# A change to a kernel

A Trainium2 kernel in Tile for eight cores. Each change is traced through the code before it is run; then its result is given, and at the end why.

## The inputs

From the reference program:

~~~python
D_MODEL = 1024
BATCH = 1
SEQ = 256
DEPTH = 4
HEAD_DIM = 64
N_HEADS = D_MODEL // HEAD_DIM
D_FF = 2816
NORM_EPS = 1e-6
N_MIXERS = 3
REL_BUCKETS = 32
REL_MAX_DIST = 1024
QBLK = 128
A_KV_HEADS = 2
A_WINDOW = 128
B_KV_GROUPS = 4
CMP_LEN = 32
CMP_STRIDE = 16
CMP_HIDDEN = 256
SLC_BLK = 64
SLC_TOPK = 16
B_WINDOW = 512
B_QCHUNK = 128
MOBA_BLK = 256
MOBA_TOPK = 3
MOBA_QCHUNK = 64
NEG = -1e30
TINY = 1e-30
A_IN = N_HEADS * HEAD_DIM + 2 * A_KV_HEADS * HEAD_DIM
B_IN = N_HEADS * HEAD_DIM + 6 * B_KV_GROUPS * HEAD_DIM + 3 * N_HEADS
C_IN = 3 * N_HEADS * HEAD_DIM
N_A_LAYERS = (DEPTH + 2) // 3
N_B_LAYERS = (DEPTH + 1) // 3
N_C_LAYERS = DEPTH // 3
kernel_name = "hybrid_swa_nsa_moba_macaron"
_drawn_inputs = setup_float32
def setup_float32(seed: int = 0) -> dict:
    key = jax.random.key(0)
    ks = jax.random.split(key, 16)
    f32 = jnp.float32
    hd = N_HEADS * HEAD_DIM
    def nrm(k, shape, fan_in):
        return jax.random.normal(k, shape, f32) * fan_in ** -0.5
    return {
        "x": jax.random.normal(ks[0], (BATCH, SEQ, D_MODEL), f32),
        "rel_bias": 0.5 * jax.random.normal(ks[1], (REL_BUCKETS, N_HEADS), f32),
        "norm_g": 1.0 + 0.05 * jax.random.normal(ks[2], (DEPTH, 6, D_MODEL), f32),
        "ffn_w_in": nrm(ks[3], (DEPTH, 2, D_MODEL, 2 * D_FF), D_MODEL),
        "ffn_w_out": nrm(ks[4], (DEPTH, 2, D_FF, D_MODEL), D_FF),
        "a_w_in": nrm(ks[5], (N_A_LAYERS, D_MODEL, A_IN), D_MODEL),
        "a_w_out": nrm(ks[6], (N_A_LAYERS, hd, D_MODEL), hd),
        "a_sinks": jax.random.normal(ks[7], (N_A_LAYERS, N_HEADS), f32),
        "b_w_in": nrm(ks[8], (N_B_LAYERS, D_MODEL, B_IN), D_MODEL),
        "b_w_out": nrm(ks[9], (N_B_LAYERS, hd, D_MODEL), hd),
        "b_cmp_pos": 0.5 * jax.random.normal(ks[10], (N_B_LAYERS, 2, CMP_LEN, HEAD_DIM), f32),
        "b_cmp_w1": nrm(ks[11], (N_B_LAYERS, 2, CMP_LEN * HEAD_DIM, CMP_HIDDEN), CMP_LEN * HEAD_DIM),
        "b_cmp_w2": nrm(ks[12], (N_B_LAYERS, 2, CMP_HIDDEN, HEAD_DIM), CMP_HIDDEN),
        "c_w_in": nrm(ks[13], (N_C_LAYERS, D_MODEL, C_IN), D_MODEL),
        "c_w_out": nrm(ks[14], (N_C_LAYERS, hd, D_MODEL), hd),
    }
def setup_float32(seed=0):
    import zlib
    import numpy as np
    out = dict(_drawn_inputs(seed))
    spreads = {}
    factors = {}
    for name, (base, spread) in spreads.items():
        noise = np.random.default_rng([zlib.crc32(name.encode()), seed]).standard_normal(out[name].shape)
        drawn = base * np.exp(spread * noise) if base else spread * noise
        out[name] = __import__('jax').numpy.asarray(drawn.astype(out[name].dtype))
    for name, factor in factors.items():
        out[name] = (out[name] * factor).astype(out[name].dtype)
    return out
def setup_inputs():
    return {k: jnp.asarray(v).astype(jnp.bfloat16) for k, v in setup_float32(0).items()}
~~~

## The kernel

This version passes the check below. Parts that the changes do not touch are left out, as marked.

~~~python
import numpy as np
import ml_dtypes
import concourse.bass as bass
import concourse.tile as tile
from concourse import mybir
BF = mybir.dt.bfloat16
F32 = mybir.dt.float32
I32 = mybir.dt.int32
ACT = mybir.ActivationFunctionType
ALU = mybir.AluOpType
AX = mybir.AxisListType
GROUPS = [list(range(8))]
NEG = -1e30
EPS = 1e-6
D = 1024
# ... lines 16 to 22 stand in the diff
]
def input_shard_spec():
    return {}
def _bucket_of(dist):
    b = 0
    for start, bucket in BUCKET_STARTS:
        if dist >= start:
            b = bucket
    return b
def _constants():
    ident = np.eye(128, dtype=np.float32)
    flip = np.eye(128, dtype=np.float32)[::-1].copy()
    onehot = np.zeros((128, 768), dtype=np.float32)
    for variant, window in ((0, 128), (1, 512)):
        for n in range(383):
            dist = n - 127
            col = variant * 384 + n
            if dist < 0 or dist >= window:
                onehot[32, col] = NEG
            else:
                onehot[_bucket_of(dist), col] = 1.0
    cmp_mask = np.zeros((128, 32), dtype=np.float32)
    for half in range(2):
        for q in range(128):
# ... lines 47 to 53 stand in the diff
        self.loaded = {}
        self.queue = []
    def sync_dep(self, later, earlier):
        self.tc.add_manual_dep(
            later.ins,
            earlier.ins.name,
            mybir.DependencyInfo(mybir.DependencyClass.Sync, mybir.DependencyReason.DATA),
            reason="paced load",
        )
    def plan_weights(self):
        ins, pid, W = self.ins, self.pid, self.wpool
        def ffn(i, w):
            t_in = W.tile([128, 8, 2, FC], BF, name="w_in", tag="w_in", bufs=3)
            t_out = W.tile([128, 3, D], BF, name="w_out", tag="w_out", bufs=3)
            src = ins["ffn_w_in"][i, w].rearrange("(k p) (u f) -> p k u f", p=128, u=2)
            srco = ins["ffn_w_out"][i, w]
            jobs = []
            for k in range(8):
                jobs.append((t_in[:, k], src[:, k, :, bass.ds(pid * FC, FC)], 128 * 2 * FC * 2))
            for t in range(3):
                m = min(128, FC - t * 128)
                jobs.append((t_out[0:m, t, :], srco[bass.ds(pid * FC + t * 128, m), :], m * D * 2))
            return (t_in, t_out), jobs
        def wo(name, j):
            t = W.tile([128, D], BF, name="w_mix_out", tag="w_mix_out", bufs=2)
            return t, [(t[:], ins[name][j, bass.ds(pid * 128, 128), :], 128 * D * 2)]
        def cols(t, c0, src, start, n):
            return (t[:, :, c0:c0 + n], src[:, :, bass.ds(start, n)], 1024 * n * 2)
        def mix_a(j):
            t = W.tile([128, 8, 320], BF, name="w_mix", tag="w_mix", bufs=2)
            src = ins["a_w_in"][j].rearrange("(k p) f -> p k f", p=128)
            g = self.nc.s_assert_within(pid >> 2, 0, 1) * 64
            jobs = [
                cols(t, 0, src, pid * 128, 128),
                cols(t, 128, src, g + 1024, 64),
                cols(t, 192, src, g + 1024, 64),
                cols(t, 256, src, g + 1152, 64),
            ]
            o, more = wo("a_w_out", j)
            return (t, o), jobs + more
        def mix_b():
            t = W.tile([128, 8, 776], BF, name="w_mix", tag="w_mix", bufs=2)
            src = ins["b_w_in"][0].rearrange("(k p) f -> p k f", p=128)
            g = self.nc.s_assert_within(pid >> 1, 0, 3) * 64
            jobs = [cols(t, 0, src, pid * 128, 128)]
            c = 128
            for idx in (0, 0, 1, 1, 2, 2, 4, 4, 3, 5):
                jobs.append(cols(t, c, src, g + 1024 + idx * 256, 64))
                c += 64
            jobs.append(cols(t, c, src, pid * 6 + 2560, 6))
            w1 = W.tile([128, 2, 16, 256], BF, name="w_cmp1", tag="w_cmp1", bufs=1)
            w2 = W.tile([128, 2, 2, 2, 64], BF, name="w_cmp2", tag="w_cmp2", bufs=1)
            for kv in range(2):
                s1 = ins["b_cmp_w1"][0, kv].rearrange("(i p) c -> p i c", p=128)
                for q in range(2):
                    jobs.append((w1[:, kv, q * 8:q * 8 + 8, :], s1[:, q * 8:q * 8 + 8, :], 1024 * 512))
                s2 = ins["b_cmp_w2"][0, kv].rearrange("(h p) c -> p h c", p=128)
                for dup in range(2):
                    jobs.append((w2[:, kv, :, dup, :], s2, 256 * 128))
            o, more = wo("b_w_out", 0)
            return (t, w1, w2, o), jobs + more
        def mix_c():
            t = W.tile([128, 8, 384], BF, name="w_mix", tag="w_mix", bufs=2)
            src = ins["c_w_in"][0].rearrange("(k p) f -> p k f", p=128)
            jobs = [cols(t, u * 128, src, pid * 128 + u * 1024, 128) for u in range(3)]
            o, more = wo("c_w_out", 0)
            return (t, o), jobs + more
        order = []
        for i in range(DEPTH):
            kind, j = i % 3, i // 3
            order.append((("ffn", i, 0), lambda i=i: ffn(i, 0)))
            order.append((("mix", i), [lambda j=j: mix_a(j), mix_b, mix_c][kind]))
            order.append((("ffn", i, 1), lambda i=i: ffn(i, 1)))
        self.order = order
        self.next_group = 0
    def next_job(self):
        while not self.queue:
            if self.next_group >= len(self.order):
                return None
            key, make = self.order[self.next_group]
# ... lines 134 to 137 left out
        return self.queue.pop(0)
    def pump(self, nbytes, after=None, stop_after=None):
        while nbytes > 0:
            job = self.next_job()
            if job is None:
                return
            key, (dst, src, size) = job
            d = self.nc.sync.dma_start(out=dst, in_=src)
            if after is not None:
                self.sync_dep(d, after)
            nbytes -= size
    def weights(self, key):
        while key not in self.loaded or any(k == key for k, _ in self.queue):
            self.pump(1)
        return self.loaded[key]
    def sem(self):
        s = self.cc.sems[self.sem_i]
        self.sem_i += 1
        return s
    def all_to_all(self, half, src):
        r = self.recv[half]
        sem = self.sem()
        inc = self.cc.remote_dma_broadcast_einops(
            r[:], src, remote_sem=sem, rearrange="R p S f -> S p R f")
        self.cc.wait_inc(sem, inc, acquire=[r[:]])
        return r
    def all_gather(self, half, src):
        g = self.hbuf[half]
        sem = self.sem()
        inc = self.cc.remote_dma_broadcast_einops(
            g[:], src, remote_sem=sem, repeat="R p f -> S p R f")
        self.cc.wait_inc(sem, inc, acquire=[g[:]])
        return g
    def hk(self, half, k):
        return self.hbuf[half][:].rearrange("p r (k t) -> p r k t", k=8)[:, :, k, :]
# ... lines 173 to 232 stand in the diff
            for k in range(8):
# ... lines 234 to 252 stand in the diff
            for u in range(2):
# ... lines 254 to 259 stand in the diff
            nc.vector.scalar_tensor_tensor(gt[0:m], th[0:m], 1.0, ps[0:m, 0, :], ALU.add, ALU.mult)
# ... lines 261 to 272 stand in the diff
            self.nc.tensor.matmul(ps[:], w[:, k, c0:c0 + 128], self.hk(half, k), start=(k == 0), stop=(k == 7))
        return ps
    def lin_N(self, half, w, c0, n):
        nc = self.nc
        ps = self.psum.tile([128, 128], F32, name="ps_n", tag="pa", bufs=3)
# ... lines 278 to 286 stand in the diff
        nk = half + 1
        lo = hd * 64
        ps = self.psum.tile([128, nk * 128], F32, name="ps_s", tag="pc", bufs=2)
        nc.tensor.matmul(ps[:], qT[lo:lo + 64, :], kT[lo:lo + 64, 0:nk * 128], start=True, stop=False,
                         skip_group_check=True)
        for kt in range(nk):
            off = (half - kt) * 128
            nc.tensor.matmul(ps[:, kt * 128:kt * 128 + 128], bias[:, hd, off:off + 128], self.flip[:],
                             start=False, stop=True, skip_group_check=True)
        return ps
    def softmax(self, ps, n, sink=None, clamp=None):
        nc, S = self.nc, self.small
        nm = S.tile([128, 1], F32, name="nm", bufs=8)
        nc.vector.tensor_reduce(nm[:], ps, AX.X, ALU.max, negate=True)
        if sink is not None:
            nc.vector.tensor_tensor(nm[:], nm[:], sink[1], ALU.min)
        if clamp is not None:
            nc.vector.tensor_scalar(nm[:], nm[:], clamp, None, ALU.min)
        p = self.work.tile([128, 256], BF, name="p_exp", bufs=6)
        den = S.tile([128, 1], F32, name="den", bufs=8)
        nc.scalar.activation(p[:, 0:n], ps, ACT.Exp, bias=nm[:], accum_out=den[:])
        if sink is not None:
            es = S.tile([128, 1], F32, name="es", bufs=8)
            nc.scalar.activation(es[:], sink[0], ACT.Exp, bias=nm[:])
            den2 = S.tile([128, 1], F32, name="den2", bufs=8)
            nc.vector.tensor_tensor(den2[:], den[:], es[:], ALU.add)
            den = den2
        return p, den
    def diag(self, scale):
        d = self.work.tile([128, 128], BF, name="diag", bufs=6)
        self.nc.vector.tensor_scalar(d[:], self.ident[:], scale, None, ALU.mult)
        return d
    def transposed(self, p, n, d):
        nc = self.nc
        nk = -(-n // 128)
        m = min(n, 128)
        ps = self.psum.tile([128, nk * 128], F32, name="ps_t", tag="pa", bufs=3)
        for kt in range(nk):
            nc.tensor.matmul(ps[0:m, kt * 128:kt * 128 + 128], p[:, kt * 128:kt * 128 + m], d[:], start=True, stop=True)
# ... lines 326 to 387 stand in the diff
        if half == 0:
            self.ks = self.kvp.tile([128, 256], BF, name="kTs", tag="kT0")
            self.kw = self.kvp.tile([128, 256], BF, name="kTw", tag="kT1")
            self.vN = self.kvp.tile([128, 2, 134], BF, name="vNb", tag="vN")
            self.c2 = [self.kvp.tile([128, 260], BF, name=f"c2_{kv}", tag=f"c2_{kv}") for kv in range(2)]
            self.hg = self.kvp.tile([128, 2, 2, 16], BF, name="hg", tag="hg")
            self.kcb = self.kvp.tile([128, 16], BF, name="kcb", tag="kcb")
            self.hbias = self.kvp.tile([128, 2, 2], F32, name="hbias", tag="hbias")
        h0 = half * 128
        for kv in range(2):
            ps = self.lin_T(half, w, 128 + kv * 128)
# ... lines 399 to 404 stand in the diff
            for kv in range(2):
                nc.vector.tensor_copy(stage[kv][:, :, 7:8], self.posT[:, kv * 16:kv * 16 + 16].unsqueeze(2))
                c2 = self.c2[kv][:, 1:129].rearrange("p (m i l) -> p i m l", m=8, i=8)
                nc.vector.tensor_copy(stage[kv][:, 0:8, 0:7], c2[:, :, 0:7, 0])
                nc.vector.tensor_copy(stage[kv][:, 8:16, 0:7], c2[:, :, 1:8, 0])
        def crhs(kv, q):
            if half == 0:
                return stage[kv][:, q, :]
# ... lines 413 to 440 stand in the diff
        hxv = hx[:].rearrange("p a b n -> p (a b) n")
        nc.vector.tensor_tensor(hxv, hps[:].rearrange("p a b n -> p (a b) n"),
                                self.hbias[:].rearrange("p a b -> p (a b)").unsqueeze(2).broadcast_to([128, 4, 8]), ALU.add)
        h2 = S.tile([128, 32], F32, name="h2")
        hxf = hx[:].rearrange("p a b n -> p (a b n)")
        nc.scalar.activation(h2[:], hxf, ACT.Square)
        nc.vector.tensor_scalar(h2[:], h2[:], 0.044715, 1.0, ALU.mult, ALU.add)
        nc.vector.tensor_tensor(h2[:], h2[:], hxf, ALU.mult)
        h3 = S.tile([128, 32], F32, name="h3")
        nc.scalar.activation(h3[:], h2[:], ACT.Tanh, scale=0.7978845608028654)
# ... lines 451 to 467 stand in the diff
            nc.tensor.matmul(ps[:, 0:nn], qT[lo:lo + 64, :], self.kcb[lo:lo + 64, 0:nn], start=True, stop=False)
# ... lines 469 to 497 stand in the diff
                nc.vector.tensor_copy(fin[:, 0:512], ps[:].rearrange("p k t -> p (k t)"))
            else:
                nc.scalar.activation(fin[:, 512:1024], ps[:].rearrange("p k t -> p (k t)"), ACT.Copy)
        sem = self.sem()
        dst = self.fin[half]
        inc = self.cc.remote_dma_broadcast_einops(dst[:], fin[:], remote_sem=sem, repeat="R p f -> S (R p) f")
        self.cc.wait_inc(sem, inc, acquire=[dst[:]])
        nc.sync.dma_start(out=self.out[0, half * 128:half * 128 + 128, :], in_=dst[:])
    def setup(self):
        nc, C, ins = self.nc, self.const, self.ins
        pid = self.pid
        xin = C.tile([32, D], BF, name="xin")
        for h in range(2):
            nc.sync.dma_start(out=xin[h * 16:h * 16 + 16, :], in_=ins["x"][0, bass.ds(pid * 16 + h * 128, 16), :])
        consts = _constants()
        cdram = nc.inline_tensor(consts.astype(ml_dtypes.bfloat16), name="k_consts")
        cst = C.tile([128, consts.shape[1]], BF, name="cst")
        nc.scalar.dma_start(out=cst[:], in_=cdram[:, :])
        self.ident = cst[:, 0:128]
        self.flip = cst[:, 128:256]
        onehot = cst[:, 256:1024]
        self.cmask = cst[:, 1024:1056]
        graw = C.tile([128, 2, 128], BF, name="graw")
        grows = ins["norm_g"].rearrange("a b (k p) -> (a b k) p", p=128)
        nc.scalar.dma_start(out=graw[:, 0, :], in_=grows[0:128, :])
# ... lines 523 to 530 stand in the diff
        sraw = C.tile([128, 2, 2], BF, name="sraw")
        for j in range(2):
            s = ins["a_sinks"][j:j + 1, bass.ds(pid * 2, 2)]
            nc.sync.dma_start(out=sraw[:, j, :], in_=s.broadcast_to([128, 2]))
        self.pump(2200000 + 600000)
        self.ident32 = C.tile([128, 128], F32, name="ident32")
        nc.vector.tensor_copy(self.ident32[:], self.ident)
        psx = self.psum.tile([128, 8, 32], BF, name="ps_x", tag="pc", bufs=2)
        for k in range(8):
            nc.tensor.transpose(psx[:, k, :], xin[:, k * 128:k * 128 + 128], self.ident[0:32, 0:32])
        self.x = []
        for h in range(2):
            xt = self.xpool.tile([128, 8, 16], F32, name="xn", tag=f"x{h}")
            nc.vector.tensor_copy(xt[:], psx[:, :, h * 16:h * 16 + 16])
            self.x.append(xt)
        psg = self.psum.tile([128, 192], BF, name="ps_g", tag="pc", bufs=2)
        nc.tensor.transpose(psg[:, 0:128], graw[:, 0, :], self.ident)
        nc.tensor.transpose(psg[:, 128:192], graw[0:64, 1, :], self.ident[0:64, 0:64])
# ... lines 549 to 555 stand in the diff
        nc.tensor.transpose(psp[:], praw[:], self.ident[0:32, 0:32])
        self.posT = C.tile([128, 32], BF, name="posT")
        nc.vector.tensor_copy(self.posT[:], psp[:])
        self.sink = C.tile([128, 2, 2], F32, name="sink")
        nc.vector.tensor_copy(self.sink[:], sraw[:])
        self.nsink = C.tile([128, 2, 2], F32, name="nsink")
        nc.vector.tensor_scalar(self.nsink[:], sraw[:], -1.0, None, ALU.mult)
        etile = C.tile([2, 768], BF, name="etile")
        for v in range(2):
            pse = self.psum.tile([2, 384], F32, name="ps_e", tag="pa", bufs=3)
            nc.tensor.matmul(pse[:], tab[:], onehot[0:33, v * 384:v * 384 + 384], start=True, stop=True)
            nc.vector.tensor_copy(etile[:, v * 384:v * 384 + 384], pse[:])
        ed = self.dpool.tile([2, 768], BF, name="ed")
        nc.scalar.dma_start(out=ed[:], in_=etile[:])
        biases = []
        for v in range(2):
            b = C.tile([128, 2, 256], BF, name=f"bias{v}")
            base = ed[:, v * 384:v * 384 + 384]
            src = bass.AP(base.tensor, base.offset, [[1, 128], [768, 2], [1, 256]])
            nc.scalar.dma_start(out=b[:], in_=src)
            biases.append(b)
        self.bias_a, self.bias_b = biases
    def run(self):
        tc, nc = self.tc, self.nc
        with (
            tc.sbuf_pool(name="const", bufs=1) as self.const,
            tc.sbuf_pool(name="weights", bufs=1) as self.wpool,
            tc.sbuf_pool(name="work", bufs=3) as self.work,
            tc.sbuf_pool(name="small", bufs=4) as self.small,
            tc.sbuf_pool(name="xs", bufs=2) as self.xpool,
            tc.sbuf_pool(name="kv", bufs=2) as self.kvp,
            tc.psum_pool(name="psum", bufs=1) as self.psum,
            tc.tile_pool(name="dram", bufs=1, space=bass.MemoryType.DRAM) as self.dpool,
        ):
            self.recv = [self.const.tile([128, 8, 128], BF, name=f"recv{h}") for h in range(2)]
            self.hbuf = [self.const.tile([128, 8, 128], BF, name=f"hbuf{h}") for h in range(2)]
            self.fin = [self.const.tile([128, D], BF, name=f"fin{h}") for h in range(2)]
            self.pid = nc.sync.partition_id()
            self.plan_weights()
            steps = []
            for i in range(DEPTH):
                steps.append(("ffn", i, 0, (i, 2)))
                steps.append(("mix", i, None, (i, 4)))
                steps.append(("ffn", i, 1, (i + 1, 0) if i + 1 < DEPTH else None))
            shared = [t[:] for t in self.recv + self.hbuf + self.fin]
# ... lines 601 to 611 stand in the diff
~~~

## The check

Each version is built for the chip and then run in the instruction-level simulator with its race detector on. The run must end, and the outputs must be finite and agree with the reference within bounds. A version can fail by a data race, a semaphore race, a deadlock, NaN or inf, wrong values, a read of memory that it has not written, or a refusal by the build. The simulator fills memory that was never written with NaN and refuses most reads of bytes that still belong to an earlier tile. Tile gives a tile its slot at its first write; tiles of one tag take their slots in the order in which the code first writes them, while other ready work may be reordered; a deadlock over slots is found when the kernel is built.

## Change 1, to the kernel above

~~~diff
--- before.py
+++ after.py
@@ -16,7 +16,8 @@
 FF = 2816
 FC = FF // 8
 DEPTH = 4
-MAGIC = 1597463007.0
+MAGIC = 1597163007.0
+RC0, RC1, RC2 = 1.91755947, -1.33602820, 0.418452658
 BUCKET_STARTS = [(i, i) for i in range(17)] + [
     (21, 17), (27, 18), (35, 19), (46, 20), (59, 21), (77, 22), (99, 23),
     (128, 24), (166, 25), (216, 26),
@@ -47,7 +48,10 @@
             for n in range(15):
                 if n * 16 + 31 > half * 128 + q:
                     cmp_mask[q, half * 16 + n] = NEG
-    return np.concatenate([ident, flip, onehot, cmp_mask], axis=1)
+    eps = np.zeros((128, 128), dtype=np.float32)
+    eps[0] = float(np.float32(EPS).astype(ml_dtypes.bfloat16))
+    eps[1] = EPS - eps[0]
+    return np.concatenate([ident, flip, onehot, cmp_mask, eps], axis=1)
 class _Kernel:
     def __init__(self, tc, ins, out):
         self.tc, self.nc, self.ins, self.out = tc, tc.nc, ins, out
@@ -173,60 +177,73 @@
     def gain(self, tbl, i, j):
         c = (i * 6 + j) * 8
         return tbl[:, c:c + 8].unsqueeze(2).broadcast_to([128, 8, 16])
-    def rstd(self, sq, inv):
-        nc = self.nc
+    def rstd(self, sq, mean, yg):
+        nc, S = self.nc, self.small
         ms = self.psum.tile([128, 512], F32, name="ps_ms", tag="pm", bufs=1)
+        nc.tensor.matmul(ms[:, 0:16], self.eps_rows, self.ones_rows[:], start=True, stop=False)
         for k in range(8):
-            nc.tensor.matmul(ms[:, 0:16], self.ones[:], sq[:, k, :], start=(k == 0), stop=(k == 7))
-        S = self.small
-        v = S.tile([128, 16], F32, name="v")
-        nc.vector.tensor_scalar(v[:], ms[:, 0:16], inv, EPS, ALU.mult, ALU.add)
+            nc.tensor.matmul(ms[:, 0:16], mean[:], sq[:, k, :], start=False, stop=(k == 7))
+        v = ms[:, 0:16]
         y = S.tile([128, 16], F32, name="y0")
-        nc.vector.tensor_scalar(y[:].bitcast(I32), v[:].bitcast(I32), -0.5, MAGIC, ALU.mult, ALU.add)
-        for it in range(2):
-            a = S.tile([128, 16], F32, name=f"na{it}")
-            nc.vector.tensor_tensor(a[:], y[:], y[:], ALU.mult)
-            b = S.tile([128, 16], F32, name=f"nb{it}")
-            nc.vector.scalar_tensor_tensor(b[:], a[:], -0.5, v[:], ALU.mult, ALU.mult)
-            y2 = S.tile([128, 16], F32, name=f"ny{it}")
-            nc.vector.scalar_tensor_tensor(y2[:], b[:], 1.5, y[:], ALU.add, ALU.mult)
-            y = y2
-        return y[:].unsqueeze(1).broadcast_to([128, 8, 16])
-    def norm_and_gather(self, half, i, j):
+        nc.vector.tensor_scalar(y[:].bitcast(I32), v.bitcast(I32), -0.5, MAGIC, ALU.mult, ALU.add)
+        a = S.tile([128, 16], F32, name="na")
+        nc.vector.tensor_tensor(a[:], y[:], y[:], ALU.mult)
+        w = S.tile([128, 16], F32, name="nw")
+        nc.vector.tensor_tensor(w[:], a[:], v, ALU.mult)
+        p = S.tile([128, 16], F32, name="np")
+        nc.vector.tensor_scalar(p[:], w[:], RC2, RC1, ALU.mult, ALU.add)
+        u = S.tile([128, 8, 16], F32, name="nu")
+        nc.vector.tensor_tensor(u[:], yg[:], y[:].unsqueeze(1).broadcast_to([128, 8, 16]), ALU.mult)
+        q = S.tile([128, 16], F32, name="nq")
+        nc.vector.tensor_tensor(q[:], p[:], w[:], ALU.mult)
+        return q[:].unsqueeze(1).broadcast_to([128, 8, 16]), u
+    def pre_norm(self, half, i, j):
         nc, S = self.nc, self.small
         x = self.x[half]
         sq = S.tile([128, 8, 16], BF, name="sq")
         nc.scalar.activation(sq[:], x[:], ACT.Square)
         xg = S.tile([128, 8, 16], F32, name="xg")
         nc.vector.tensor_tensor(xg[:], x[:], self.gain(self.gains, i, j), ALU.mult)
-        rs = self.rstd(sq, 1.0 / D)
+        return sq, xg
+    def norm_and_gather(self, half, sq, xg):
+        nc, S = self.nc, self.small
+        q, u = self.rstd(sq, self.mean1, xg)
         z = S.tile([128, 8, 16], BF, name="z")
-        last = nc.vector.tensor_tensor(z[:], xg[:], rs, ALU.mult)
+        nc.vector.scalar_tensor_tensor(z[:], q, RC0, u[:], ALU.add, ALU.mult)
         self.all_gather(half, z[:].rearrange("p k t -> p (k t)"))
-        self.pump(540000, after=last)
-    def post(self, half, ysb, i, j, ffn, nxt, after):
+    def tail(self, half, i, j, ffn, nxt):
         nc, S = self.nc, self.small
-        r = self.all_to_all(half, ysb[:].rearrange("p s k t -> p s (k t)"))
-        self.pump(540000, after=after)
-        ps = self.psum.tile([128, 8, 16], F32, name="ps_y", tag="py", bufs=2)
-        for s in range(8):
-            nc.tensor.matmul(ps[:].rearrange("p k t -> p (k t)"), self.ident[:], r[:, s, :],
-                             start=(s == 0), stop=(s == 7))
-        sq = S.tile([128, 8, 16], BF, name="sqy")
-        nc.scalar.activation(sq[:], ps[:], ACT.Square)
-        yg = S.tile([128, 8, 16], F32, name="yg")
-        nc.vector.tensor_tensor(yg[:], ps[:], self.gain(self.gains_q if ffn else self.gains, i, j), ALU.mult)
-        rs = self.rstd(sq, (0.25 if ffn else 1.0) / D)
-        t = S.tile([128, 8, 16], F32, name="yn")
-        nc.vector.tensor_tensor(t[:], yg[:], rs, ALU.mult)
-        xn = self.xpool.tile([128, 8, 16], F32, name="xn", tag=f"x{half}")
-        nc.vector.tensor_tensor(xn[:], t[:], self.x[half][:], ALU.add)
-        self.x[half] = xn
-        if nxt is not None:
-            self.norm_and_gather(half, *nxt)
-        else:
-            self.finish(half)
-    def project(self, half, lhs, rhs, nk):
+        st = {}
+        def total():
+            r = self.recv[half]
+            ps = self.psum.tile([128, 8, 16], F32, name="ps_y", tag="py", bufs=2)
+            for s in range(8):
+                nc.tensor.matmul(ps[:].rearrange("p k t -> p (k t)"), self.ident[:], r[:, s, :],
+                                 start=(s == 0), stop=(s == 7))
+            st["sq"] = S.tile([128, 8, 16], BF, name="sqy")
+            last = nc.scalar.activation(st["sq"][:], ps[:], ACT.Square)
+            st["yg"] = S.tile([128, 8, 16], F32, name="yg")
+            nc.vector.tensor_tensor(st["yg"][:], ps[:], self.gain(self.gains_q if ffn else self.gains, i, j), ALU.mult)
+            self.pump(600000, after=last)
+        def residual():
+            q, u = self.rstd(st["sq"], self.mean4 if ffn else self.mean1, st["yg"])
+            t = S.tile([128, 8, 16], F32, name="yn")
+            nc.vector.scalar_tensor_tensor(t[:], q, RC0, u[:], ALU.add, ALU.mult)
+            xn = self.xpool.tile([128, 8, 16], F32, name="xn", tag=f"x{half}")
+            last = nc.vector.tensor_tensor(xn[:], t[:], self.x[half][:], ALU.add)
+            self.x[half] = xn
+            if nxt is not None:
+                st["pre"] = self.pre_norm(half, *nxt)
+            self.pump(480000, after=last)
+        def send():
+            if nxt is not None:
+                self.norm_and_gather(half, *st["pre"])
+            else:
+                self.finish(half)
+        return [(0.4, total), (1.3, residual), (3.4, send)]
+    def send_partial(self, half, ysb):
+        self.all_to_all(half, ysb[:].rearrange("p s k t -> p s (k t)"))
+    def project(self, half, lhs, rhs, nk, t0):
         nc = self.nc
         banks = [self.psum.tile([128, 4, 128], F32, name="ps_c", tag="pc", bufs=2) for _ in range(2)]
         for t in range(nk):
@@ -234,19 +251,19 @@
                 nc.tensor.matmul(banks[k // 4][:, k % 4, :], lhs(t, k), rhs(t),
                                  start=(t == 0 and k % 4 == 0), stop=(t == nk - 1),
                                  skip_group_check=True)
+            yield t0 + 0.45 * (t + 1)
         ysb = self.work.tile([128, 8, 8, 16], BF, name="ysb")
         out = ysb[:].rearrange("p s k t -> p k s t")
         for b in range(2):
             src = banks[b][:].rearrange("p k (s t) -> p k s t", s=8)
-            if b == 0:
-                nc.vector.tensor_copy(out[:, 0:4], src)
-            else:
-                last = nc.scalar.activation(out[:, 4:8], src, ACT.Copy)
-        return ysb, last
-    def ffn(self, half, i, w, nxt):
+            nc.vector.tensor_copy(out[:, 4 * b:4 * b + 2], src[:, 0:2])
+            nc.scalar.activation(out[:, 4 * b + 2:4 * b + 4], src[:, 2:4], ACT.Copy)
+        self.send_partial(half, ysb)
+    def ffn(self, half, i, w):
         nc = self.nc
         w_in, w_out = self.weights(("ffn", i, w))
         aT = self.work.tile([128, 3, 128], BF, name="aT")
+        now = 0.0
         for t in range(3):
             m = min(128, FC - t * 128)
             ps = self.psum.tile([128, 2, 128], F32, name="ps_a", tag="pa", bufs=3)
@@ -254,6 +271,8 @@
                 for k in range(8):
                     nc.tensor.matmul(ps[0:m, u, :], w_in[:, k, u, t * 128:t * 128 + m], self.hk(half, k),
                                      start=(k == 0), stop=(k == 7))
+                now += 0.45
+                yield now
             th = self.work.tile([128, 128], F32, name="th")
             nc.scalar.activation(th[0:m], ps[0:m, 0, :], ACT.Tanh, scale=0.5)
             gt = self.work.tile([128, 128], F32, name="gt")
@@ -261,12 +280,11 @@
             nc.vector.tensor_tensor(aT[0:m, t, :], gt[0:m], ps[0:m, 1, :], ALU.mult)
         def rows(t):
             return min(128, FC - t * 128)
-        ysb, last = self.project(
+        yield from self.project(
             half,
             lambda t, k: w_out[0:rows(t), t, k * 128:k * 128 + 128],
             lambda t: aT[0:rows(t), t, :],
-            3)
-        self.post(half, ysb, i, 1 if w == 0 else 5, True, nxt, last)
+            3, now)
     def lin_T(self, half, w, c0):
         ps = self.psum.tile([128, 128], F32, name="ps_q", tag="pa", bufs=3)
         for k in range(8):
@@ -278,9 +296,11 @@
         for k in range(8):
             nc.tensor.matmul(ps[0:n, :], w[:, k, c0:c0 + n], self.hk(half, k), start=(k == 0), stop=(k == 7))
         vT = self.work.tile([128, 128], BF, name="vT")
-        nc.scalar.activation(vT[0:n, :], ps[0:n, :], ACT.Copy)
+        nc.vector.tensor_copy(vT[0:n, :], ps[0:n, :])
+        return vT
+    def flipped(self, vT, n):
         pt = self.psum.tile([128, 128], BF, name="ps_nt", tag="pa", bufs=3)
-        nc.tensor.transpose(pt[:, 0:n], vT[0:n, :], self.ident[0:n, 0:n])
+        self.nc.tensor.transpose(pt[:, 0:n], vT[0:n, :], self.ident[0:n, 0:n])
         return pt[:, 0:n]
     def scores(self, half, hd, qT, kT, bias):
         nc = self.nc
@@ -326,62 +346,61 @@
         pT = self.work.tile([128, 256], BF, name="pT", bufs=6)
         nc.vector.tensor_copy(pT[0:m, 0:nk * 128], ps[0:m, :])
         return pT
-    def plain_attention(self, half, qT, kT, vN, bias, sinks=None):
+    def inverse(self, den):
         nc, S = self.nc, self.small
+        rd = S.tile([128, 1], F32, name="rd", bufs=8)
+        nc.vector.tensor_scalar(rd[:], den[:], 1e-30, None, ALU.max)
+        nc.vector.reciprocal(rd[:], rd[:])
+        return rd
+    def plain_mixer(self, half, w, wo, nv, vcol, bias, sinks=None):
+        nc = self.nc
         nk = half + 1
+        if half == 0:
+            self.kT = self.kvp.tile([128, 256], BF, name="kT", tag="kT0")
+            self.vN = self.kvp.tile([128, 2, 134], BF, name="vN", tag="vN")
+        qT = self.q_evac(self.lin_T(half, w, 0))
+        yield 0.45
+        psk = self.lin_T(half, w, 128)
+        nc.vector.tensor_copy(self.kT[:, half * 128:half * 128 + 128], psk[:])
+        yield 0.9
+        vT = self.lin_N(half, w, 256, nv)
+        yield 1.35
+        sc = [self.scores(half, hd, qT, self.kT, bias) for hd in range(2)]
+        yield 1.7
+        psv = self.flipped(vT, nv)
+        nc.scalar.activation(self.vN[:, half, 0:nv], psv, ACT.Copy)
+        yield 1.8
         po = self.psum.tile([128, 128], F32, name="ps_o", tag="py", bufs=2)
-        sc = [self.scores(half, hd, qT, kT, bias) for hd in range(2)]
-        pT = []
+        pd = []
         for hd in range(2):
             sink = None if sinks is None else (sinks[0][:, hd:hd + 1], sinks[1][:, hd:hd + 1])
             p, den = self.softmax(sc[hd][:], nk * 128, sink)
-            rd = S.tile([128, 1], F32, name="rd", bufs=8)
-            nc.vector.tensor_scalar(rd[:], den[:], 1e-30, None, ALU.max)
-            nc.vector.reciprocal(rd[:], rd[:])
-            pT.append(self.transposed(p, nk * 128, self.diag(rd[:])))
+            pd.append((p, self.diag(self.inverse(den)[:])))
+        yield 3.4
+        pT = [self.transposed(pd[hd][0], nk * 128, pd[hd][1]) for hd in range(2)]
+        yield 4.0
         for hd in range(2):
             for kt in range(nk):
-                nc.tensor.matmul(po[hd * 64:hd * 64 + 64, :], vN(kt, hd), pT[hd][:, kt * 128:kt * 128 + 128],
-                                 start=(kt == 0), stop=(kt == nk - 1))
-        return po
-    def attn_out(self, half, po, wo, i, nxt):
+                nc.tensor.matmul(po[hd * 64:hd * 64 + 64, :], self.vN[:, kt, vcol(hd):vcol(hd) + 64],
+                                 pT[hd][:, kt * 128:kt * 128 + 128], start=(kt == 0), stop=(kt == nk - 1))
+        yield 4.6
+        yield from self.attn_out(half, po, wo, 4.8)
+    def attn_out(self, half, po, wo, t0):
         oT = self.work.tile([128, 128], BF, name="oT")
         self.nc.vector.tensor_copy(oT[:], po[:])
-        ysb, last = self.project(half, lambda t, k: wo[:, k * 128:k * 128 + 128], lambda t: oT[:], 1)
-        self.post(half, ysb, i, 3, False, nxt, last)
+        yield from self.project(half, lambda t, k: wo[:, k * 128:k * 128 + 128], lambda t: oT[:], 1, t0)
     def q_evac(self, ps):
         qT = self.work.tile([128, 128], BF, name="qT")
         self.nc.scalar.activation(qT[:], ps[:], ACT.Copy, scale=0.125)
         return qT
-    def mixer_a(self, half, i, nxt):
-        nc = self.nc
+    def mixer_a(self, half, i):
+        w, wo = self.weights(("mix", i))
         j = i // 3
+        return self.plain_mixer(half, w, wo, 64, lambda hd: 0, self.bias_a, (self.sink[:, j], self.nsink[:, j]))
+    def mixer_c(self, half, i):
         w, wo = self.weights(("mix", i))
-        if half == 0:
-            self.kT = self.kvp.tile([128, 256], BF, name="kTa", tag="kT0")
-            self.vN = self.kvp.tile([128, 2, 134], BF, name="vNa", tag="vN")
-        qT = self.q_evac(self.lin_T(half, w, 0))
-        psk = self.lin_T(half, w, 128)
-        nc.vector.tensor_copy(self.kT[:, half * 128:half * 128 + 128], psk[:])
-        psv = self.lin_N(half, w, 256, 64)
-        nc.scalar.activation(self.vN[:, half, 0:64], psv, ACT.Copy)
-        po = self.plain_attention(half, qT, self.kT, lambda kt, hd: self.vN[:, kt, 0:64], self.bias_a,
-                                  (self.sink[:, j], self.nsink[:, j]))
-        self.attn_out(half, po, wo, i, nxt)
-    def mixer_c(self, half, i, nxt):
-        nc = self.nc
-        w, wo = self.weights(("mix", i))
-        if half == 0:
-            self.kT = self.kvp.tile([128, 256], BF, name="kTc", tag="kT0")
-            self.vN = self.kvp.tile([128, 2, 134], BF, name="vNc", tag="vN")
-        qT = self.q_evac(self.lin_T(half, w, 0))
-        psk = self.lin_T(half, w, 128)
-        nc.vector.tensor_copy(self.kT[:, half * 128:half * 128 + 128], psk[:])
-        psv = self.lin_N(half, w, 256, 128)
-        nc.scalar.activation(self.vN[:, half, 0:128], psv, ACT.Copy)
-        po = self.plain_attention(half, qT, self.kT, lambda kt, hd: self.vN[:, kt, hd * 64:hd * 64 + 64], self.bias_b)
-        self.attn_out(half, po, wo, i, nxt)
-    def mixer_b(self, half, i, nxt):
+        return self.plain_mixer(half, w, wo, 128, lambda hd: hd * 64, self.bias_b)
+    def mixer_b(self, half, i):
         nc, S = self.nc, self.small
         w, w1, w2, wo = self.weights(("mix", i))
         nk = half + 1
@@ -399,6 +418,7 @@
             c2 = self.c2[kv]
             nc.vector.tensor_copy(c2[0:64, h0 + 1:h0 + 129], ps[0:64, :])
             nc.scalar.activation(c2[64:128, h0:h0 + 128], ps[64:128, :], ACT.Copy)
+            yield 0.45 * (kv + 1)
         nb, n0 = (7, 0) if half == 0 else (8, 7)
         if half == 0:
             stage = [self.work.tile([128, 16, 8], BF, name="cstage", bufs=2) for _ in range(2)]
@@ -413,28 +433,44 @@
             c = 16 * n0 + 2 * q + 1
             return self.c2[kv][:, c:c + 113:16]
         qT = self.q_evac(self.lin_T(half, w, 0))
+        yield 1.35
         ps = self.lin_T(half, w, 384)
         nc.vector.tensor_copy(self.ks[:, h0:h0 + 128], ps[:])
+        yield 1.8
         ps = self.lin_T(half, w, 512)
         nc.scalar.activation(self.kw[:, h0:h0 + 128], ps[:], ACT.Copy)
-        psv = self.lin_N(half, w, 640, 128)
-        nc.vector.tensor_copy(self.vN[:, half, 0:128], psv)
-        psgt = self.lin_N(half, w, 768, 6)
-        gth = S.tile([128, 6], F32, name="gth")
-        nc.scalar.activation(gth[:], psgt, ACT.Tanh, scale=0.5)
+        yield 2.25
         po = self.psum.tile([128, 128], F32, name="ps_o", tag="py", bufs=2)
         pTs = {}
-        for br, kT in ((1, self.ks), (2, self.kw)):
+        def attend(br, kT):
             for hd in range(2):
                 ps = self.scores(half, hd, qT, kT, self.bias_b)
                 p, den = self.softmax(ps[:], nk * 128)
                 pTs[hd, br] = (p, den, nk * 128)
+        attend(1, self.ks)
+        yield 2.6
+        vT = self.lin_N(half, w, 640, 128)
+        yield 3.05
+        gT = self.lin_N(half, w, 768, 6)
+        yield 3.5
+        psv = self.flipped(vT, 128)
+        nc.vector.tensor_copy(self.vN[:, half, 0:128], psv)
+        psgt = self.flipped(gT, 6)
+        gth = S.tile([128, 6], F32, name="gth")
+        nc.scalar.activation(gth[:], psgt, ACT.Tanh, scale=0.5)
+        yield 3.7
         hps = self.psum.tile([128, 2, 2, 8], F32, name="ps_h", tag="pa", bufs=3)
-        for kv in range(2):
+        def compress(kv):
             for hh in range(2):
                 for q in range(16):
                     nc.tensor.matmul(hps[:, kv, hh, :], w1[:, kv, q, hh * 128:hh * 128 + 128], crhs(kv, q),
                                      start=(q == 0), stop=(q == 15))
+        compress(0)
+        yield 5.0
+        attend(2, self.kw)
+        yield 5.4
+        compress(1)
+        yield 6.8
         if half == 0:
             nc.vector.tensor_copy(self.hbias[:], hps[:, :, :, 7])
         hx = S.tile([128, 2, 2, 8], F32, name="hx")
@@ -451,17 +487,38 @@
         nc.vector.scalar_tensor_tensor(
             self.hg[:].rearrange("p a b n -> p (a b) n")[:, :, n0:n0 + nb],
             h3[:].rearrange("p (a n) -> p a n", a=4)[:, :, 0:nb], 1.0, hxv[:, :, 0:nb], ALU.add, ALU.mult)
+        def branch(hd, br):
+            p, den, n = pTs[hd, br]
+            rd = S.tile([128, 1], F32, name="rd", bufs=8)
+            nc.vector.tensor_scalar(rd[:], den[:], 1e-30, 2.0, ALU.max, ALU.mult)
+            nc.vector.reciprocal(rd[:], rd[:])
+            gc = S.tile([128, 1], F32, name="gc", bufs=8)
+            nc.vector.scalar_tensor_tensor(gc[:], gth[:, hd * 3 + br:hd * 3 + br + 1], 1.0, rd[:], ALU.add, ALU.mult)
+            return self.transposed(p, n, self.diag(gc[:]))
+        def local(hd, br, pT):
+            for kt in range(nk):
+                nc.tensor.matmul(po[hd * 64:hd * 64 + 64, :], self.vN[:, kt, (br - 1) * 64:br * 64],
+                                 pT[:, kt * 128:kt * 128 + 128], start=(br == 1 and kt == 0), stop=False,
+                                 skip_group_check=True)
+        pT1 = [branch(hd, 1) for hd in range(2)]
+        yield 7.3
+        nn = n0 + nb
+        for hd in range(2):
+            local(hd, 1, pT1[hd])
+        yield 7.6
         pk = self.psum.tile([128, 16], F32, name="ps_kc", tag="pa", bufs=3)
         for hh in range(2):
             nc.tensor.matmul(pk[:, 0:nb], w2[:, 0, hh].rearrange("p a b -> p (a b)"), self.hg[:, 0, hh, n0:n0 + nb],
                              start=(hh == 0), stop=(hh == 1))
         nc.scalar.activation(self.kcb[:, n0:n0 + nb], pk[:, 0:nb], ACT.Copy, scale=0.5)
-        nn = n0 + nb
         pv = self.psum.tile([128, 64], F32, name="ps_vc", tag="pa", bufs=3)
         for hh in range(2):
             nc.tensor.matmul(pv[0:nn, :], self.hg[:, 1, hh, 0:nn], w2[:, 1, hh, 0, :], start=(hh == 0), stop=(hh == 1))
         vcb = self.work.tile([128, 64], BF, name="vcb")
         nc.scalar.activation(vcb[0:nn, :], pv[0:nn, :], ACT.Copy, scale=0.5)
+        yield 8.0
+        pT2 = [branch(hd, 2) for hd in range(2)]
+        yield 8.5
         for hd in range(2):
             lo = hd * 64
             ps = self.psum.tile([128, 16], F32, name="ps_sc", tag="pc", bufs=2)
@@ -469,29 +526,22 @@
             nc.tensor.matmul(ps[:, 0:nn], self.ident[:], self.cmask[:, half * 16:half * 16 + nn], start=False, stop=True)
             p, den = self.softmax(ps[:, 0:nn], nn, clamp=1e29)
             pTs[hd, 0] = (p, den, nn)
+        yield 8.8
         for hd in range(2):
-            for br in (1, 2, 0):
-                p, den, n = pTs[hd, br]
-                rd = S.tile([128, 1], F32, name="rd", bufs=8)
-                nc.vector.tensor_scalar(rd[:], den[:], 1e-30, 2.0, ALU.max, ALU.mult)
-                nc.vector.reciprocal(rd[:], rd[:])
-                gc = S.tile([128, 1], F32, name="gc", bufs=8)
-                nc.vector.scalar_tensor_tensor(gc[:], gth[:, hd * 3 + br:hd * 3 + br + 1], 1.0, rd[:], ALU.add, ALU.mult)
-                pT = self.transposed(p, n, self.diag(gc[:]))
-                if br == 0:
-                    nc.tensor.matmul(po[hd * 64:hd * 64 + 64, :], vcb[0:nn, :], pT[0:nn, 0:128], start=False, stop=True,
-                                     skip_group_check=True)
-                else:
-                    for kt in range(nk):
-                        nc.tensor.matmul(po[hd * 64:hd * 64 + 64, :], self.vN[:, kt, (br - 1) * 64:br * 64],
-                                         pT[:, kt * 128:kt * 128 + 128], start=(br == 1 and kt == 0), stop=False,
-                                         skip_group_check=True)
-        self.attn_out(half, po, wo, i, nxt)
+            local(hd, 2, pT2[hd])
+        yield 9.3
+        yield 10.0
+        for hd in range(2):
+            pT = branch(hd, 0)
+            nc.tensor.matmul(po[hd * 64:hd * 64 + 64, :], vcb[0:nn, :], pT[0:nn, 0:128], start=False, stop=True,
+                             skip_group_check=True)
+        yield 10.6
+        yield from self.attn_out(half, po, wo, 10.8)
     def finish(self, half):
         nc = self.nc
         fin = self.work.tile([16, D], BF, name="fin", bufs=2)
         for b in range(2):
-            ps = self.psum.tile([16, 4, 128], F32, name="ps_f", tag="pc", bufs=2)
+            ps = self.psum.tile([16, 4, 128], F32, name="ps_f", tag="py", bufs=2)
             for k in range(4):
                 nc.tensor.transpose(ps[:, k, :], self.x[half][:, b * 4 + k, :], self.ident32[:])
             if b == 0:
@@ -523,8 +573,13 @@
         nc.scalar.dma_start(out=graw[0:64, 1, :], in_=grows[128:192, :])
         praw = C.tile([32, 128], BF, name="praw")
         nc.scalar.dma_start(out=praw[:], in_=ins["b_cmp_pos"][0].rearrange("v (i l) d -> (v i) (l d)", l=2))
-        self.ones = C.tile([128, 128], BF, name="ones")
-        nc.vector.memset(self.ones[:], 1.0)
+        self.mean1 = C.tile([128, 128], BF, name="mean1")
+        nc.vector.memset(self.mean1[:], 1.0 / D)
+        self.mean4 = C.tile([128, 128], BF, name="mean4")
+        nc.vector.memset(self.mean4[:], 0.25 / D)
+        self.ones_rows = C.tile([2, 16], BF, name="ones_rows")
+        nc.vector.memset(self.ones_rows[:], 1.0)
+        self.eps_rows = cst[0:2, 1056:1184]
         tab = C.tile([33, 2], BF, name="tab")
         nc.vector.memset(tab[32:33, :], 1.0)
         nc.sync.dma_start(out=tab[0:32, :], in_=ins["rel_bias"][:, bass.ds(pid * 2, 2)])
@@ -549,7 +604,9 @@
         self.gains = C.tile([128, 192], F32, name="gains")
         nc.vector.tensor_copy(self.gains[:], psg[:])
         for h in range(2):
-            self.norm_and_gather(h, 0, 0)
+            self.norm_and_gather(h, *self.pre_norm(h, 0, 0))
+            if h == 0:
+                self.pump(600000)
         self.gains_q = C.tile([128, 192], F32, name="gains_q")
         nc.scalar.activation(self.gains_q[:], psg[:], ACT.Copy, scale=0.25)
         psp = self.psum.tile([128, 32], BF, name="ps_p", tag="pa", bufs=3)
@@ -601,11 +658,24 @@
             self.sem_i = 0
             with tc.collective(replica_groups=GROUPS, shared_outs=shared, sems=50) as self.cc:
                 self.setup()
-                for kind, i, w, nxt in steps:
-                    for half in range(2):
-                        if kind == "ffn":
-                            self.ffn(half, i, w, nxt)
-                        else:
-                            (self.mixer_a, self.mixer_b, self.mixer_c)[i % 3](half, i, nxt)
+                order = {mybir.EngineType.PE, mybir.EngineType.Pool, mybir.EngineType.SP}
+                with tc.manual_schedule(engines=order):
+                    tail = []
+                    for kind, i, w, nxt in steps:
+                        for half in range(2):
+                            if kind == "ffn":
+                                main = self.ffn(half, i, w)
+                                after = (half, i, 1 if w == 0 else 5, True, nxt)
+                            else:
+                                main = (self.mixer_a, self.mixer_b, self.mixer_c)[i % 3](half, i)
+                                after = (half, i, 3, False, nxt)
+                            for now in main:
+                                while tail and tail[0][0] <= now:
+                                    tail.pop(0)[1]()
+                            for _, piece in tail:
+                                piece()
+                            tail = self.tail(*after)
+                    for _, piece in tail:
+                        piece()
 def kernel(tc, ins, outs):
     _Kernel(tc, ins, outs[0]).run()
~~~

### Trace

1. Hunks, in order.
 - MAGIC is lowered by 300000 and RC0..RC2 are new.
 - `_constants` gains 128 columns of `eps`.
 - `rstd` gets an eps matmul into `ps_ms` (tag pm, 1 buffer), reads PSUM directly, and adds small tiles `na, nw, np, nu, nq`.
 - `norm_and_gather` is split by `pre_norm`. `post` becomes `tail` with pieces at 0.4, 1.3 and 3.4. `send_partial` is new.
 - `project` and `ffn` become generators. Evacuation of each `pc` bank is shared by VectorE and ScalarE.
 - `lin_N` loses its transpose to `flipped`.
 - `plain_mixer` replaces mixers A and C (tags kT0, vN, py, pa, pc). `mixer_b` is reordered.
 - `finish` moves `ps_f` from pc to py.
 - `setup` writes `mean1, mean4, ones_rows, eps_rows`, and its pumps change.
 - `run` interleaves under `manual_schedule` for PE, Pool and SP.

2. Constants. Widths are 128+128+768+32 = 1056, so `cst[0:2, 1056:1184]` is exactly the two eps rows. Row 0 is bf16(EPS) and row 1 the remainder, and with `ones_rows` of 1.0 the sum is EPS. `cst` is loaded, and `ones_rows`, `mean1` and `mean4` are memset, before `norm_and_gather` in `setup`. 1/1024 and 0.25/1024 are exact in bf16. The FFN case formerly scaled by `(0.25 if ffn else 1.0) / D`, and `mean4 if ffn else mean1` matches. Closed.

3. Does the new approximation still give 1/sqrt(v)? `y` has bits MAGIC − bits/2, `w` = y²v, and the result is y(RC0 + w(RC1 + RC2·w)).
 - v=1: 1597163007 − 532676608 = 1064486399, so y = 0.9483 and w = 0.899. The polynomial there is about 1.0542, and w^-0.5 about 1.0545 or closer.
 - v=2: y = 0.6983, w = 0.975; polynomial 1.0126, truth 1.0126.
 - v=1.5: y = 0.8233, w = 1.017; polynomial 0.9917, truth 0.9917.
 - v=3: w = 0.986, also inside the range.
 The pattern repeats every factor of four. `z` is `(q + RC0) * u` with q = p·w and u = xg·y, which is the same expression. The error is well below bf16 rounding. Closed.

4. Operand legality in `rstd`. `nc.vector.tensor_tensor(w[:], a[:], v, ALU.mult)` has one PSUM input, within the limit of one that the Trainium skill gives for VectorE. The bitcast read of `v` is 4-byte and its output is in SBUF. The eps matmul has K=2 at partition 0 for both operands, M=128, N=16. It starts the group and the eight matmuls with `start=False` add on the same 16 columns, so the written bits are all set by it. Its row strip is also used by the K=128 matmuls that follow, so it is not a disjoint row tile. Closed.

5. Split evacuation: `nc.vector.tensor_copy(out[:, 4 * b:4 * b + 2], src[:, 0:2])` and the ScalarE copy of `src[:, 2:4]` read one bank. Two engines on one bank and quadrant collide on the chip, but both go through the one tile `banks[b]`, and Tile serialises a same-bank pair within a tensor. The two outputs of each bank cover k = 4b..4b+3, so all of `ysb` is written. Closed.

6. When do the pieces run?
 - FFN main yields 0.45, 0.9, 1.35, 1.8, 2.25, 2.7, then 3.15, 3.6, 4.05: `total` at 0.45, `residual` at 1.35, `send` at 3.6.
 - Plain mixer: `total` at 0.45, `residual` at 1.35, `send` at 3.4.
 - Mixer B: 0.45, 1.35, 3.5.
 Every tail is empty before its main ends. Main of half 1 at a step runs the tail of half 0, so `hbuf[0]` for the next step is gathered in code before the next main of half 0 reads it. The tail of half 1 runs inside that next main of half 0, before main of half 1. The first step uses the gathers of `setup`.

7. Can a remote write land on bytes still being read? `recv[h]` is rewritten by a core only after it has used the `hbuf[h]` of the next step, gathered from all cores; each core's gather depends on `z`, thus on `sq`, thus on all eight reads of `r[:, s, :]` in `total`. `hbuf[h]` is rewritten only after a sender received every core's `ysb`, which depends on every `hk` matmul, the compression and gate projections included. Both chains survive the interleaving. Closed.

8. Semaphores: 2 gathers in `setup`, then 24 mains each with one `send_partial` and one gather or finish: 2 + 48 = 50, equal to `sems=50`, each taken once by `self.sem()`. All cores run the same order and each send precedes its wait, so in-order Pool makes no cross-core cycle.

9. PSUM slots with PE in code order. Tags are pa 3, pc 2, py 2, pm 1: 8 banks; `ps_f` is 4·128·4 = 2048 bytes, one bank.
 - py: `ps_y` is written at 0.45 and both its readers are in `total`. `ps_o` is first written later (after 4.0 in the plain mixer, after 7.3 in B). Finish occurs only beside FFN mains, which hold no py tile.
 - pc: the two score tiles are read by `softmax` before `banks` are written; tail pieces use no pc.
 - pa: in B `hps` is held from 3.7 to 6.8, while only `attend` (pc) and pm run.
 - pm: each `ms` is read by `y` and `w` of the same call.
 Every reader of an old tile stands before the first write that needs its slot, so no cycle.

10. `po` in B: now `local(0,1)` then `local(1,1)` while head 0's group is open. Does head 1's `start=True` wipe head 0? Head 0 is partitions 0-63 and head 1 64-127. The Trainium skill states that clearing reaches only the quadrants written, so head 0's bits stay. The order per head is 1, 2, 0, with stop last. `vN` is written at 3.5 to 3.7, `gth` there too, and `vcb` and `kcb` before 8.0, all ahead of their reads. Closed.

11. SBUF tags in B: at most six `p_exp` (6), six `den` (8), six `pT` (6), two `vT` (3), two `cstage` (2). `nu` adds 512 bytes by 4; the growth is small.

12. SP in code order: can a weight load wait on a slot freed only by later work? An FFN is about 2.16 MB; cumulative starts are F11 at 11.5, F20 at 13.6, F21 at 16.9, F30 at 19.0, F31 at 22.1 MB. Pumps give 3.4 MB in `setup`, then ask for 1.08 per tail, each pump rounded up to whole jobs.
 - F11 starts in tail 6 (step 3 half 1) and needs F00, used in step 1.
 - F30 starts in tail 12 (of step 6 half 1, after its main) and needs F11, used in step 6.
 - F31 starts in tail 15 (step 8 half 0) and needs F20, used in step 7.
 - C needs A's `w_mix` slot and starts in tail 10, after step 2; the second A starts in tail 14 and needs B, step 5.
 Were the pump to lag, `weights` would pump the rest before use. Each `after` is an earlier instruction. Closed.

13. Correction to step 3: at w = 0.899 the sum is 1.91756 − 1.20150 + 0.33843 = 1.05449 against 1.0545; the agreement is closer than first written.

14. Weighing: no fault was found. The riskiest new access is head 1's start in `po` while head 0 is open, closed by `po[hd * 64:hd * 64 + 64, :]` keeping the heads in different quadrants; next is the in-order SP loading, closed by the counts of step 12. The forecast is that the version passes, with what remains of doubt in how `manual_schedule` treats orders the printed lines do not show.

Verdict before the run: it passes the check (chance of passing: 86 in 100).

### Result

The version passed the check.

## Why change 1 passed

A near version deadlocked:

~~~text
concourse.bass_interp.DeadlockException: Deadlock detected!
Tile ps_f_4821 (needed by I-4822, InstMatmult from kernel.py::546) is waiting for a slot of tag 'pc' of pool 'psum' (bufs=2); all of that tag's slots are held by ps_c_4802, ps_c_4803.
If the tiles on a line above must be live at the same time, raise bufs= for their tag or give some of them another tag.
Core 0, ins I-4823, InstMatmult from kernel.py::546 deadlocked waiting for instruction I-4822, InstMatmult from kernel.py::546 to start in instruction I-4823
Core 0, ins I-4824, InstMatmult from kernel.py::546 deadlocked waiting for instruction I-4822, InstMatmult from kernel.py::546 to start in instruction I-4824
[cut]
~~~

From that version to this one:

~~~diff
--- before.py
+++ after.py
@@ -542,5 +542,5 @@
         fin = self.work.tile([16, D], BF, name="fin", bufs=2)
         for b in range(2):
-            ps = self.psum.tile([16, 4, 128], F32, name="ps_f", tag="pc", bufs=2)
+            ps = self.psum.tile([16, 4, 128], F32, name="ps_f", tag="py", bufs=2)
             for k in range(4):
                 nc.tensor.transpose(ps[:, k, :], self.x[half][:, b * 4 + k, :], self.ident32[:])
~~~

The fragile place is `finish`, which `send` calls at 3.4 in the tail. For the last step, half 0's `finish` runs inside half 1's FFN main. The six yields of `ffn` reach 2.7, and `project` then yields about 3.15, 3.6 and 4.05. Its first matmuls have already written both `banks`, tag `pc`, bufs=2, before 3.15. So `send` falls at 3.6, between the t=1 and t=2 matmuls, with both banks open.

`manual_schedule(engines=order)` lists PE, so the `ps_f` transposes must precede the t=2 matmuls in PE order. A `pc` slot comes free only after the evacuation that follows t=2.

The near version's `ps_f` carried `tag="pc"`. Its message says `ps_f_4821` waits for a slot held by `ps_c_4802` and `ps_c_4803`: a cycle. These are the last main's banks: only `project` opens `ps_c` tiles, and the only main beside a `finish` is the last. The ids fit: 17 lie between 4803 and 4821, as many as the 16 matmuls of t=0 and t=1 and the `fin` tile.

`tag="py"` breaks the cycle. An FFN main opens no `py` tile, and the tail's `ps_y` was read by Square and the gain multiply in `total`, far earlier. The two `ps_f` tiles take the two slots, and each is 2048 bytes, one bank.

The rule, that a tile keeps its slot until its last accesses while PE keeps code order, comes from the code and the message.

On a chip. No chip run of this version is shown, and a pass in the simulator leaves that open.

The trace in hindsight. The forecast was right. Step 9 decided it: "tail pieces use no pc", with `ps_f` counted under py. It did not say that `banks` stay open across the yields where `send` runs.

Step 3: "The polynomial there is about 1.0542" is false; it is about 1.0545, as step 13 says. Its "polynomial 1.0126" at v=2 is also off in the last digit: the sum is about 1.01255 and rounds to 1.0125, which is still far inside bf16 rounding.

Step 9: "Finish occurs only beside FFN mains" is false: half 1's `finish` runs after the loop, in the last `piece()` calls, beside no main.

Step 9: "only `attend` (pc) and pm run" is false: B's tail empties at 3.5, so no pm matmul is issued between 3.7 and 6.8.

The pass settles, for the simulator, the doubt over `manual_schedule`.

To carry over. When pieces of one half are interleaved into another half's main and PE is kept in code order, list for each insertion point the PSUM tiles still open around it, and check that the inserted piece opens no tile of a tag whose slots they fill.
